# A change to a kernel

A Trainium2 kernel in raw Bass. Each change is traced through the code before it is run; then its result is given, and at the end why.

## The inputs

From the reference program:

~~~python
D_MODEL = 1024
BATCH = 1
SEQ = 512
DEPTH = 2
CHUNK = 64
Q_BLOCK = 128
N_MIXERS = 3
D_FF = 2816
EPS = 1e-6
A_HEADS = 8
A_KV_HEADS = 2
A_GROUP = A_HEADS // A_KV_HEADS
A_HEAD_DIM = 128
IDX_HEADS = 8
IDX_DIM = 64
TOPK_MAX = 256
A_SIZES = (A_HEADS * A_HEAD_DIM, A_KV_HEADS * A_HEAD_DIM, A_KV_HEADS * A_HEAD_DIM, IDX_HEADS * IDX_DIM, IDX_DIM, IDX_HEADS)
B_HEADS = 8
B_HEAD_DIM = 128
B_SIZES = (B_HEADS * B_HEAD_DIM, B_HEADS * B_HEAD_DIM, B_HEADS * B_HEAD_DIM, B_HEADS, B_HEADS * B_HEAD_DIM)
C_HEADS = 4
C_KEY_DIM = D_MODEL // 2
C_VAL_DIM = D_MODEL
C_HK = C_KEY_DIM // C_HEADS
C_HV = C_VAL_DIM // C_HEADS
C_GATE_RANK = 16
C_GATE_TAU = 16.0
C_SIZES = (C_KEY_DIM, C_KEY_DIM, C_VAL_DIM, C_VAL_DIM, C_GATE_RANK)
N_A = len(range(0, DEPTH, N_MIXERS))
N_B = len(range(1, DEPTH, N_MIXERS))
N_C = len(range(2, DEPTH, N_MIXERS))
kernel_name = "hybrid_dsa_fox_gla_macaron_adaln"
_drawn_inputs = setup_inputs
def setup_inputs(seed: int = 0) -> dict:
    key = jax.random.key(seed)
    ks = jax.random.split(key, 24)
    nrm = lambda k, shape, s: jax.random.normal(k, shape, jnp.float32) * s
    D = D_MODEL
    return {
        "x": nrm(ks[0], (BATCH, SEQ, D), 1.0),
        "c": nrm(ks[1], (BATCH, D), 1.0),
        "mod_w": nrm(ks[2], (DEPTH, D, 9 * D), 0.5 * D ** -0.5),
        "mod_b": nrm(ks[3], (DEPTH, 9 * D), 0.02),
        "ffn1_w_gu": nrm(ks[4], (DEPTH, D, 2 * D_FF), D ** -0.5),
        "ffn1_w_down": nrm(ks[5], (DEPTH, D_FF, D), D_FF ** -0.5),
        "ffn2_w_gu": nrm(ks[6], (DEPTH, D, 2 * D_FF), D ** -0.5),
        "ffn2_w_down": nrm(ks[7], (DEPTH, D_FF, D), D_FF ** -0.5),
        "post_gain": 1.0 + nrm(ks[8], (DEPTH, D), 0.02),
        "dsa_w_in": nrm(ks[9], (N_A, D, sum(A_SIZES)), D ** -0.5),
        "dsa_q_gain": 1.0 + nrm(ks[10], (N_A, A_HEAD_DIM), 0.02),
        "dsa_k_gain": 1.0 + nrm(ks[11], (N_A, A_HEAD_DIM), 0.02),
        "dsa_w_out": nrm(ks[12], (N_A, A_HEADS * A_HEAD_DIM, D), (A_HEADS * A_HEAD_DIM) ** -0.5),
        "fox_w_in": nrm(ks[13], (N_B, D, sum(B_SIZES)), D ** -0.5),
        "fox_f_bias": jax.random.uniform(ks[14], (N_B, B_HEADS), jnp.float32, 1.0, 4.0),
        "fox_q_gain": 1.0 + nrm(ks[15], (N_B, B_HEAD_DIM), 0.02),
        "fox_k_gain": 1.0 + nrm(ks[16], (N_B, B_HEAD_DIM), 0.02),
        "fox_w_out": nrm(ks[17], (N_B, B_HEADS * B_HEAD_DIM, D), (B_HEADS * B_HEAD_DIM) ** -0.5),
        "gla_w_in": nrm(ks[18], (N_C, D, sum(C_SIZES)), D ** -0.5),
        "gla_w_gate_up": nrm(ks[19], (N_C, C_GATE_RANK, C_KEY_DIM), C_GATE_RANK ** -0.5),
        "gla_b_gate": nrm(ks[20], (N_C, C_KEY_DIM), 0.1),
        "gla_o_gain": 1.0 + nrm(ks[21], (N_C, C_HV), 0.02),
        "gla_w_out": nrm(ks[22], (N_C, C_VAL_DIM, D), C_VAL_DIM ** -0.5),
    }
def setup_inputs(seed=0):
    import zlib
    import numpy as np
    out = dict(_drawn_inputs(seed))
    spreads = {}
    factors = {'dsa_q_gain': 8.0, 'dsa_k_gain': 8.0, 'fox_q_gain': 21.596, 'fox_k_gain': 8.0}
    for name, (base, spread) in spreads.items():
        noise = np.random.default_rng([zlib.crc32(name.encode()), seed]).standard_normal(out[name].shape)
        drawn = base * np.exp(spread * noise) if base else spread * noise
        out[name] = __import__('jax').numpy.asarray(drawn.astype(out[name].dtype))
    for name, factor in factors.items():
        out[name] = (out[name] * factor).astype(out[name].dtype)
    return out
~~~

## The kernel

This version passes the check below. Parts that the changes do not touch are left out, as marked.

~~~python
from contextlib import ExitStack
import concourse.bass as bass
from concourse import mybir
from concourse.alu_op_type import AluOpType as ALU
F32 = mybir.dt.float32
F32R = mybir.dt.float32r
BF16 = mybir.dt.bfloat16
ACT = mybir.ActivationFunctionType
P = 128
D = 1024
SEQ = 512
KT = D // P
NB = SEQ // P
D_FF = 2816
FF_TILES = D_FF // P
THIRDS = [(0, 8), (8, 8), (16, FF_TILES - 16)]
EPS = 1e-6
HEADS = 8
KV_HEADS = 2
GROUP = HEADS // KV_HEADS
HD = 128
IDX_HEADS = 8
IDX_DIM = 64
CHUNK = 64
EARLY = 6
TOPK = 128
MASKED = -1e30
OUTSIDE = -2e38
TAKEN = -3e38
RING = 4
MOD_COLS = 9 * D // P
MOD_FIRST = 2 * KT
MOD_SLOTS = 5
MOD_RING = 4
MOD_SEMS = 5
NCOL = 2 * MOD_COLS + 2 * KT + 5
GAIN_AT = 2 * MOD_COLS
HEAD_AT = GAIN_AT + 2 * KT
BOFF = [0, 128, 384, 768]
KEYS = 1280
TOFF = [0, 512, 896, 1152]
FFN_UNITS = 2 * FF_TILES + 3 * KT
DSA_UNITS = 5 + 2 * KV_HEADS + HEADS + KT
FOX_UNITS = 1 + 4 * HEADS + KT
FFN_BASE = [0, FFN_UNITS + DSA_UNITS, 2 * FFN_UNITS + DSA_UNITS, 3 * FFN_UNITS + DSA_UNITS + FOX_UNITS]
DSA_BASE = FFN_UNITS
FOX_BASE = 3 * FFN_UNITS + DSA_UNITS
UNITS = 4 * FFN_UNITS + DSA_UNITS + FOX_UNITS
def first_tile(t):
    return KT * (1 - t % 2) + t // 2
AHEAD_UNITS = [base + q for base in (DSA_BASE, FFN_BASE[1], FFN_BASE[2], FOX_BASE, FFN_BASE[3]) for q in range(2)]
AHEAD_ST = [1, 1, 2, 2, 3, 3, 5, 5, 6, 6]
AHEAD_OF = [range(0, 4), range(4, 6), range(6, 10), range(0)]
AHEAD_DOWN = {0: (0, 1, 3), 1: (0, 1, 5), 2: (0, 1, 6), 3: (0, 1, 7), 4: (1, 1, 2), 5: (1, 1, 6), 6: (2, 1, 2), 7: (2, 1, 3), 8: (2, 1, 5), 9: (2, 1, 6)}
FFN_TILES = [MOD_FIRST, MOD_FIRST + 48, MOD_FIRST + 96, 2 * MOD_COLS]
def third_units(f, t):
    base = FFN_BASE[f] + sum(2 * THIRDS[u][1] + KT for u in range(t))
    return base, base + 2 * THIRDS[t][1]
# ... lines 59 to 68 stand in the diff
              [(0, 0, n) for n in (3, 3, 3, 4, 4, 4)] + [(0, 1, d) for d in (0, 0, 0, 1, 1, 1, 2, 2, 2, 3, 3, 3, 4, 4, 5, 5, 6, 6, 7, 7)]
# ... lines 70 to 76 stand in the diff
PRODUCTS = 7
GROUP_OF = ((0, 2), (2, 4), (4, 6), (6, 7))
def first_sum(f):
    return min(a for a in SUM_PAIRS if a >= FFN_BASE[f])
def rank(s):
    return s + (PRODUCTS - 2) * sum(a < s for a in SUM_PAIRS)
def summed(s):
    return s in SUM_PAIRS or s - 1 in SUM_PAIRS
def third_start(s):
    return max(third_units(f, t)[0] for f in range(4) for t in range(3) if third_units(f, t)[0] <= s)
def split_free(s):
    if not summed(s - RING):
        return rank(s - RING) + 1
    last = max(a for a in SUM_PAIRS if a < s)
    return rank(last) + GROUP_OF[s - last - 2][1]
def group_free(s, g):
    if s - 2 in SUM_PAIRS:
        return rank(s - 2) + GROUP_OF[g][1]
    return rank(s - RING + g) + 1
def raw_free(s):
    a = s - RING
    if not summed(a):
        return rank(a) + 1
    return rank(a) + 6 if a in SUM_PAIRS else rank(a - 1) + PRODUCTS
def dot_at(m):
    return m % 3 + 1, 2 * (m // 6) + m % 2
def turned_before(J):
    return 3 * min(J, HEADS) + NB * max(J - HEADS, 0)
def build(nc, xt, cvec, columns, mod_t, w_units, out):
    ctx = ExitStack()
    with ctx:
        def sb(name, shape, dt=F32):
            return ctx.enter_context(nc.sbuf_tensor(name, shape, dt))
        def sem(name):
            return ctx.enter_context(nc.semaphore(name))
        wraw = sb("wraw", [P, RING, KT, P])
        whi = sb("whi", [P, RING, KT, P], F32R)
        wlo = sb("wlo", [P, RING, KT, P], F32R)
        xT = sb("xT", [P, KT, SEQ])
        h_hi = sb("h_hi", [P, KT, SEQ], F32R)
        h_lo = sb("h_lo", [P, KT, SEQ], F32R)
        hid_hi = sb("hid_hi", [P, KT, SEQ], F32R)
        hid_lo = sb("hid_lo", [P, KT, SEQ], F32R)
        mod_tile = sb("mod_tile", [P, D])
        cond = sb("cond", [P, D])
        act_tmp = sb("act_tmp", [P, 2, SEQ])
        dve_tmp = sb("dve_tmp", [P, 2, SEQ])
        sq = sb("sq", [P, 2, SEQ])
        ssum = sb("ssum", [P, SEQ])
        ident = sb("ident", [P, P])
        gain_scale = sb("gain_scale", [P, KT])
        gain_sums = sb("gain_sums", [P, NB])
        ident_r = sb("ident_r", [P, P], F32R)
        ident_b = sb("ident_b", [P, P], BF16)
        causal = sb("causal", [P, P], BF16)
        ones = sb("ones", [P, P])
        masked_col = sb("masked_col", [P, 1])
        minus_half = sb("minus_half", [P, NB * HEADS])
        modc = sb("modc", [P, 2 * MOD_COLS])
        cols = sb("cols", [P, NCOL])
        gate = sb("gate", [P, KT])
        shift_out = sb("shift_out", [P, 4])
        kgain = sb("kgain", [P, 2])
        var = sb("var", [P, 2, NB * HEADS])
        rstd = sb("rstd", [P, 2, NB * HEADS])
        root = sb("root", [P, 2, 2, 2 * NB], F32R)
        rowmax = sb("rowmax", [P, 4, NB])
        negmax = sb("negmax", [P, 4, NB])
        rowsum = sb("rowsum", [P, 4, NB])
        rowinv = sb("rowinv", [P, 4, NB])
        iw = sb("iw", [P, NB * 8])
        top8 = sb("top8", [P, 8])
        deviation = sb("deviation", [P, NB])
        mix = sb("mix", [P, 4 * SEQ + 2 * KEYS + 4 * NB * P], F32R)
        def mixed(at, n):
            return mix[:, at:at + n]
        qk = mixed(0, 4 * SEQ).rearrange("p (t n) -> p t n", t=4)
        pt_hi, pt_lo = mixed(4 * SEQ, KEYS), mixed(4 * SEQ + KEYS, KEYS)
        v_hi, v_lo = (mixed(4 * SEQ + 2 * KEYS + n * 2 * NB * P, 2 * NB * P)
                      .rearrange("p (g b n) -> p g b n", g=2, b=NB) for n in range(2))
        t_hi, t_lo = ([mixed(D * (3 * n + m), D).rearrange("p (k n) -> p k n", k=4) for m in range(3)] for n in range(2))
        ARENA = 6400
        arena = sb("arena", [P, ARENA])
        def piece(at, n):
            return arena[:, at:at + n]
        mod_slot = [piece(D * n, D) for n in (4, 5)] + [mod_tile[:, :]] + [tile.rearrange("p a n -> p (a n)") for tile in (act_tmp, sq)]
        ring_slot = [mod_tile[:, :]] + [piece(n * D, D) for n in (2, 3, 4)]
        late_slot = [piece(0, D), piece(D, D), mod_tile[:, :], piece(2 * D, D)]
        def late_first(t):
            return FFN_TILES[2] if t >= FFN_TILES[2] else FFN_TILES[1] + KT
        def late_place(t):
            m = t - late_first(t)
            return m % 3 if m < 6 else (m - 6) % 4
        front_slot = late_slot + [piece(4 * D, D), piece(5 * D, D)]
        def front_place(t):
# ... lines 172 to 179 stand in the diff
        def tile_slot(t):
            if t < MOD_FIRST:
                return mod_slot[t % MOD_SLOTS]
            if FFN_TILES[1] <= t < FFN_TILES[1] + KT:
                return ring_slot[t % MOD_RING]
            return late_slot[late_place(t)] if t >= FFN_TILES[1] else front_slot[front_place(t)]
        gains = cols[:, GAIN_AT:GAIN_AT + 2 * KT]
        f_bias = cols[0:HEADS, HEAD_AT + 4:HEAD_AT + 5]
        def modulation(st):
            v, layer, which = NORM[st]
            base = MOD_COLS * layer + 3 * KT * which
            return v, base, gain_scale if st == 3 else modc[:, base + KT:base + 2 * KT]
        def shift_at(st, u):
            n = u + (2 if st in (2, 6) else 0)
            return shift_out[:, n:n + 1]
        def ahead(a):
            return piece(3 * D, D) if a in AHEAD_OF[1] else piece(a % 2 * D, D)
        def wsum(u, two):
            return piece(12 * SEQ + u * P, P) if two else mod_tile[:, u * P:(u + 1) * P]
        def head_gain(n):
            return cols[:, HEAD_AT + n:HEAD_AT + n + 1]
        mask = piece(0, KEYS)
        ik_hi, ik_lo = hid_hi[:, 4, :], hid_lo[:, 4, :]
        relu = piece(2304, 4 * SEQ).rearrange("p (t n) -> p t n", t=4)
        ikx = piece(4352, SEQ)
        ikd = piece(4864, SEQ)
        dsa_k = piece(5376, 2 * SEQ).rearrange("p (t n) -> p t n", t=2)
        dsa_vT = (piece(1280, SEQ), dve_tmp[:, 0, :])
        dsa_S = [piece(KEYS * (1 + n), KEYS) for n in range(4)]
        gain_sum, gain_sq = piece(0, SEQ), piece(SEQ, 2 * SEQ).rearrange("p (t n) -> p t n", t=2)
        fox_qk = piece(0, 2 * SEQ).rearrange("p (t n) -> p t n", t=2)
        fox_vT = piece(1024, SEQ)
        fox_sig = piece(1536, 2 * SEQ).rearrange("p (t n) -> p t n", t=2)
        fox_nb = piece(2560, 2 * SEQ).rearrange("p (t n) -> p t n", t=2)
        fox_S = [piece(3584, KEYS), piece(4864, KEYS)]
        cum = piece(4864, SEQ)
        fox_kb, dsa_kb = sq[:, 1, :], pt_lo[:, 0:KV_HEADS * SEQ].bitcast(F32)
        full = piece(0, KT * SEQ).rearrange("p (k n) -> p k n", k=KT)
        wcomb = piece(KT * SEQ, 4 * SEQ).rearrange("p (w k n) -> p w k n", w=4, k=4)
        one_keep, two_keep = sq[:, 0, 0:HALF], sq[:, 0, HALF:SEQ]
        three_keep, five_keep = sq[:, 1, 0:HALF], sq[:, 1, HALF:SEQ]
        ups = ssum[:, :]
        first, second = slice(0, HALF), slice(HALF, SEQ)
        low_k, high_k = slice(0, 4), slice(4, KT)
        b11, b12 = full[:, low_k, first], full[:, low_k, second]
        b21, b22 = full[:, high_k, first], full[:, high_k, second]
        T_DIFF = ((b11, b12, b11), (b12, b22, b12), (b22, b22, b11), (b21, b21, b22))
        T_SPLIT = ((b11, t_hi[0], t_lo[0]), (b12, t_hi[1], t_lo[1]), (b22, t_hi[2], t_lo[2]),
                   (b21, h_hi[:, low_k, second], h_lo[:, low_k, second]))
        MOVING = ((h_hi[:, low_k, first], h_lo[:, low_k, first]), (h_hi[:, high_k, first], h_lo[:, high_k, first]),
                  (t_hi[2], t_lo[2]), (t_hi[0], t_lo[0]), (t_hi[1], t_lo[1]),
# ... lines 231 to 238 stand in the diff
            return bank[x][:, first], bank[z][:, first], bank[z + 1][:, first], low[:, z:z + 2, first]
        def weight_group(s, g):
            if g == 0:
                return wraw[:, s % RING, :, :]
            if g == 3:
                return wraw[:, (s + 1) % RING, high_k, :]
            return wcomb[:, 2 * g - 2:2 * g, :, :].rearrange("p w k n -> p (w k) n")
        def split_group(tile, s, g):
            return tile[:, (third_start(s) + g) % RING, low_k if g == 3 else slice(0, KT), :]
        def by_block(ap):
            return ap.rearrange("q (b p) -> q b p", b=NB)
        def from_row(ap):
            return ap.rearrange("q (p b) -> q b p", b=NB)
        low = ctx.enter_context(nc.psum_tensor("bank012345", [P, 6, SEQ], F32))
        high = [ctx.enter_context(nc.psum_tensor(f"bank{i}", [P, SEQ], F32)) for i in (6, 7)]
        bank = [low[:, n, :] for n in range(6)] + [b[:, :] for b in high]
        cond_wide = low[:, 4:6, :].rearrange("p a n -> p (a n)")
        S_BANK, T_BANK, KV_BANK, STAT, RB, MODB, OB, VB = (4, 5), (6, 2), (2, 3), 3, 6, 5, 7, 4
        V_BANK, FOX_STAT = (6, 1), 5
        DOT_BANK = (2, 3, 4, 5, 6, 7)
        DSA_S_AT = ((4, 0), (4, P), (5, 0), (0, 0))
        DSA_OUT, DSA_OB = (0, 4, 5, 6, 0, 4, 3, 0), (7, 1)
        FOX_S_BANK, FOX_VB, FOX_OUT = (4, 5, 6, 2), 3, (0, 1, 4, 3, 0, 1, 4, 3)
        OUT_BANK = {2: DSA_OUT, 6: FOX_OUT}
        EARLY_BANK = {1: (4, 2), 4: (4, 2)}
        SHIFT_BANK = 5
        FFN_ST = {1: 2, 2: 3, 3: 6}
        SUM_ST = [FFN_ST[f] for f in SUM_FFN if f]
        NORM = {1: (1, 0, 1), 2: (2, 0, 2), 3: (3, 1, 0), 5: (4, 1, 1), 6: (5, 1, 2)}
        LAST_RB = (RB, VB)
        RB_BEFORE = {1: 2, 2: 3, 3: 4, 4: 6, 5: 7}
        TURNS = [(0, 1, 6), (1, 2, 2), (2, 4, 3)]
        raw_in = [sem(f"raw_in{s}") for s in range(RING)]
        hi_ready, lo_ready, unit_done, evicted = sem("hi_ready"), sem("lo_ready"), sem("unit_done"), sem("evicted")
        x_in = [sem(f"x_in{k}") for k in range(KT)]
        c_in, cols_in, const_ready, bf_ready, one_added = (
            sem("c_in"), sem("cols_in"), sem("const_ready"), sem("bf_ready"), sem("one_added"))
        silu_ready, cond_spread, cond_kept, first_added = (
            sem("silu_ready"), sem("cond_spread"), sem("cond_kept"), sem("first_added"))
        first_in = [sem(f"first_in{s}") for s in range(MOD_SLOTS)]
        ring_in = [sem(f"ring_in{s}") for s in range(MOD_SEMS)]
        mod_done, h_full = sem("mod_done"), sem("h_full")
        sq_ready, ssum_added, stat_done = sem("sq_ready"), sem("ssum_added"), sem("stat_done")
        var_ready, rstd_ready, root_ready, rb_ready = sem("var_ready"), sem("rstd_ready"), sem("root_ready"), sem("rb_ready")
        normed, h_rounded, h_ready = sem("normed"), sem("h_rounded"), sem("h_ready")
        act_out, hid_rounded, hid_ready = sem("act_out"), sem("hid_rounded"), sem("hid_ready")
        posted = sem("posted")
        shift_ready, early_rounded, early_ready, early_used = (
            sem("shift_ready"), sem("early_rounded"), sem("early_ready"), sem("early_used"))
        rb_kept, early_scaled, early_gated = sem("rb_kept"), sem("early_scaled"), sem("early_gated")
        gained = sem("gained")
        ahead_in = [sem("ahead_in0"), sem("ahead_in1")]
        shift_summed = sem("shift_summed")
        linked = sem("linked")
        iq_rounded, ik_rounded, ik_split = sem("iq_rounded"), sem("ik_rounded"), sem("ik_split")
        iw_ready = sem("iw_ready")
        ik_spread, iw_turned, dots_done, relu_ready, relu_used = (
            sem("ik_spread"), sem("iw_turned"), sem("dots_done"), sem("relu_ready"), sem("relu_used"))
        qk_sq, qk_stat, k_ready = sem("qk_sq"), sem("qk_stat"), sem("k_ready")
        root_out, root_in, cum_out = sem("root_out"), sem("root_in"), sem("cum_out")
        nb_in = [sem("nb_in0"), sem("nb_in1")]
        v_turned, v_rounded, v_ready = sem("v_turned"), sem("v_rounded"), sem("v_ready")
        q_rounded, q_split, qk_normed, qk_rounded = sem("q_rounded"), sem("q_split"), sem("qk_normed"), sem("qk_rounded")
        s_done, masked, negmax_ready, exp_done, p_ready = (
            sem("s_done"), sem("masked"), sem("negmax_ready"), sem("exp_done"), sem("p_ready"))
        p_turned, pt_rounded, pt_ready = sem("p_turned"), sem("pt_rounded"), sem("pt_ready")
        inverted, pv_done, gated = sem("inverted"), sem("pv_done"), sem("gated")
        fox_turned, fox_rounded, fox_split = sem("fox_turned"), sem("fox_rounded"), sem("fox_split")
        fz_ready, ls_ready, cum_ready = sem("fz_ready"), sem("ls_ready"), sem("cum_ready")
        scaled = sem("scaled")
        gsq_ready, gsum_added = sem("gsq_ready"), sem("gsum_added")
        stored, deviation_ready = sem("stored"), sem("deviation_ready")
        h_whole, t_diffed, t_rounded, t_split = sem("h_whole"), sem("t_diffed"), sem("t_rounded"), sem("t_split")
        w_combined, one_kept, two_kept = sem("w_combined"), sem("one_kept"), sem("two_kept")
        three_kept, five_kept, up_kept = sem("three_kept"), sem("five_kept"), sem("up_kept")
        gates_added, up_added = sem("gates_added"), sem("up_added")
        k_roots = nc.dram_tensor("k_roots", (HEADS + KV_HEADS, SEQ), F32).ap()
        cum_rows = nc.dram_tensor("cum_rows", (HEADS, SEQ), F32).ap()
        block = ctx.enter_context(nc.Block())
        def ahead_first(a):
# ... lines 319 to 333 left out
        def _(sp):
# ... lines 335 to 338 left out
            def first_mod(t):
                if t >= MOD_SLOTS:
                    sp.wait_ge(mod_done, t - MOD_SLOTS + 1)
# ... lines 342 to 356 left out
            for t in range(4, MOD_FIRST):
                first_mod(t)
            for f in range(4):
                for t, (f0, k) in enumerate(THIRDS):
                    up, down = third_units(f, t)
                    for s in range(max(up, RING), down):
# ... lines 363 to 369 left out
                        if t == 2 and s == up + (2, None, 1, None)[f] if f in (0, 2) else False:
                            sp.wait_ge(mod_done, FFN_TILES[f + 1])
# ... lines 372 to 391 left out
        def _(pool):
# ... lines 393 to 401 left out
            def fetch_front(t):
                pool.wait_ge(mod_done, front_free(t))
                if t == MOD_FIRST + FIRST_EARLY + 3:
                    pool.wait_ge(t_split, 3)
                if t == MOD_FIRST + FIRST_PAIRS + 3:
                    pool.wait_ge(t_split, 4)
                pool.dma_start(tile_slot(t), mod_t[t, :, :]).then_inc(ring_in[(t - MOD_FIRST) % MOD_SEMS], 16)
            def fetch(t):
# ... lines 410 to 412 left out
                pool.wait_ge(mod_done, max(t - (0 if m == 0 else 2 if 3 <= m < n + 3 else MOD_RING - 1), MOD_FIRST))
                if m in (0, n + 3):
                    pool.wait_ge(t_split, 4 * sum(t >= FFN_TILES[f] for f in (1, 2)) + (4 if m else 3))
                pool.dma_start(tile_slot(t), mod_t[t, :, :]).then_inc(ring_in[(t - MOD_FIRST) % MOD_SEMS], 16)
# ... lines 417 to 515 left out
        def _(act):
# ... lines 517 to 616 left out
            def ffn(f, st):
                for t, (f0, k) in enumerate(THIRDS):
# ... lines 619 to 652 left out
                    if f in SUM_FFN:
# ... lines 654 to 656 left out
                        for n in range(0, PLAIN_PAIRS[f][t], 2):
                            up_body(up + 2 * n, 0, n, f > 0 and t == n == 0)
                            if t == 0:
                                for m in T_ROUND_AT[f].get(n, ()):
                                    if m == 3 and PLAIN_PAIRS[f][t] < k:
                                        group_hi(up + 2 * PLAIN_PAIRS[f][t], 3)
                                    round_t(f, m)
                        for tile in range(PLAIN_PAIRS[f][t], k):
                            sum_pair(up + 2 * tile, tile, t == 0 and tile == PLAIN_PAIRS[f][t])
# ... lines 666 to 757 left out
            act.wait_ge(mod_done, MOD_FIRST)
# ... lines 759 to 857 left out
                    act.activation(pt_hi[:, TOFF[t0]:TOFF[t0] + w], bank[at][:, 0:w], ACT.Copy)\
                        .then_inc(fox_rounded, 1)
            def fox_output(j):
                act.wait_ge(gated, j + 1)
                act.activation(hid_hi[:, j, :], dve_tmp[:, 1, :], ACT.Copy).then_inc(hid_rounded, 1)
            def fox_scale(j):
                if j >= 2:
                    act.wait_ge(fox_turned, 3 * (j - 1))
                for b, at in enumerate(FOX_S_BANK):
                    w = (b + 1) * P
                    act.wait_ge(s_done, NB * (HEADS + j) + b + 1)
                    act.activation(fox_S[j % 2][:, BOFF[b]:BOFF[b] + w], bank[at][:, 0:w], ACT.Copy,
                                   scale=rstd[:, (9 + j) % 2, b:b + 1]).then_inc(scaled, 1)
            for j in range(HEADS):
                n = U + 1 + 4 * j
                if j:
                    act.wait_ge(unit_done, rank(n) + 1)
                    act.wait_ge(qk_stat, 9 + j)
                    act.activation(act_tmp[:, 0, :], bank[n % 2], ACT.Square).then_inc(qk_sq, 1)
                    hi(n + 4)
                    act.wait_ge(evicted, n + 1)
                    act.activation(qk[:, 0, :], fox_qk[:, 0, :], ACT.Copy).then_inc(qk_rounded, 1)
                act.wait_ge(unit_done, rank(n) + 2)
                act.activation(act_tmp[:, 1, :], bank[(n + 1) % 2], ACT.Square).then_inc(qk_sq, 1)
                if j:
                    fox_rounds(j - 1)
                else:
                    act.wait_ge(early_scaled, 2)
                    act.activation(act_tmp[:, 0, :], sq[:, 1, :], ACT.Square, bias=shift_out[:, 1:2], scale=1.0)\
                        .then_inc(qk_sq, 1)
                    act.wait_ge(evicted, U + 1)
                    act.activation(qk[:, 0, :], fox_qk[:, 0, :], ACT.Copy).then_inc(qk_rounded, 1)
                hi(n + 5)
                if j == 0:
                    act.wait_ge(fz_ready, 1)
                    act.activation(z_small, z_small, ACT.Exp).then_inc(ls_ready, 1)
                    act.wait_ge(ls_ready, 1)
                    act.activation(z_small, z_small, ACT.Ln, bias=ones[0:HEADS, 0:1], scale=1.0).then_inc(ls_ready, 1)
                if j:
                    fox_output(j - 1)
                act.wait_ge(unit_done, rank(n) + 3)
                act.wait_ge(evicted, n + 2)
                if j:
                    act.activation(fox_vT, bank[n % 2], ACT.Copy).then_inc(evicted, 1)
                hi(n + 6)
                act.wait_ge(qk_normed, 3 + j)
                act.activation(qk[:, 1, :], fox_qk[:, 1, :], ACT.Copy).then_inc(qk_rounded, 1)
                act.wait_ge(v_turned, 3 + j)
                act.activation(v_hi[:, j % 2, :, :], bank[FOX_VB], ACT.Copy).then_inc(v_rounded, 1)
                act.wait_ge(unit_done, rank(n) + 4)
                act.activation(fox_sig[:, j % 2, :], bank[(n + 1) % 2], ACT.Sigmoid).then_inc(evicted, 1)
                fox_scale(j)
                for b in range(NB):
                    exps(HEADS + j, fox_S, b)
                hi(n + 7)
            fox_rounds(HEADS - 1)
            fox_output(HEADS - 1)
            down_stats(U + 33, 5 + 1)
            round_h(6, FFN_BASE[3])
            ffn(3, 7)
        @block.vector
        def _(dve):
            links = [0]
            def link(ins):
                links[0] += 1
                ins.then_inc(linked, 1)
                dve.wait_ge(linked, links[0])
            def lo(s, i=0):
                if s >= UNITS:
                    return
                dve.wait_ge(hi_ready, rank(s) + 1 + RING * i)
                dve.tensor_tensor(wlo[:, s % RING, :, :], wraw[:, s % RING, :, :], whi[:, s % RING, :, :].bitcast(F32),
                                  ALU.subtract).then_inc(lo_ready, 1)
            def group_lo(s, g):
                dve.wait_ge(hi_ready, rank(s) + GROUP_OF[g][1])
                dve.tensor_tensor(split_group(wlo, s, g), weight_group(s, g), split_group(whi, s, g).bitcast(F32),
                                  ALU.subtract).then_inc(lo_ready, GROUP_OF[g][1] - GROUP_OF[g][0])
            def next_lo(s, g):
                if s + 2 in SUM_PAIRS:
                    group_lo(s + 2, g)
# ... lines 938 to 943 stand in the diff
                    dve.wait_ge(lo_ready, rank(SUM_PAIRS[n - 1]) + GROUP_OF[2][1])
                dve.wait_ge(raw_in[g], 16 * (s // RING + 1))
                dve.wait_ge(raw_in[u], 16 * ((s + 1) // RING + 1))
                dve.tensor_tensor(wcomb[:, 1, :, :], a21, a22, ALU.add).then_inc(w_combined, 1)
                dve.tensor_tensor(wcomb[:, 2, :, :], a11, a21, ALU.subtract)
                dve.wait_ge(w_combined, 4 * n + 1)
                dve.tensor_tensor(wcomb[:, 0, :, :], wcomb[:, 1, :, :], a11, ALU.subtract).then_inc(w_combined, 1)
                dve.wait_ge(w_combined, 4 * n + 2)
                dve.tensor_tensor(wcomb[:, 3, :, :], a12, wcomb[:, 0, :, :], ALU.subtract).then_inc(w_combined, 2)
            def diff_t(f, m):
                dst, a, b = T_DIFF[m]
                i = SUM_FFN.index(f)
                if f:
                    dve.wait_ge(h_whole, KT * (i - 1) + (KT if m else KT // 2))
                else:
                    dve.wait_ge(h_ready, KT)
                if m:
                    dve.wait_ge(t_diffed, 4 * i + m)
                dve.tensor_tensor(dst, a, b, ALU.subtract).then_inc(t_diffed, 1)
            def split_t(f, m):
                src, hi_, dst = T_SPLIT[m]
                dve.wait_ge(t_rounded, 4 * SUM_FFN.index(f) + m + 1)
                dve.tensor_tensor(dst, src, hi_.bitcast(F32), ALU.subtract).then_inc(t_split, 1)
            def hid_rest(tile, rounded):
                dve.wait_ge(hid_rounded, rounded)
                dve.tensor_tensor(hid_lo[:, tile, :], dve_tmp[:, tile % 2, :], hid_hi[:, tile, :].bitcast(F32), ALU.subtract)\
                    .then_inc(hid_ready, 1)
            def sum_pair(s, tile, outs, rounded):
                n, j, q = SUM_PAIRS.index(s), rank(s), tile % 2
                zw = sum_banks(s)[3]
                if s + 2 in SUM_PAIRS:
                    combine(s + 2)
                if s - 2 in SUM_PAIRS:
                    hid_rest(tile - 1, rounded - 1)
                next_lo(s, 0)
                next_lo(s, 1)
                dve.wait_ge(five_kept, n + 1)
                dve.wait_ge(three_kept, n + 1)
                dve.tensor_tensor(ups[:, second], three_keep, five_keep, ALU.add).then_inc(up_added, 1)
                dve.wait_ge(two_kept, n + 1)
                dve.wait_ge(unit_done, j + 6)
                dve.tensor_tensor(act_tmp[:, q, :].rearrange("p (t n) -> p t n", t=2), zw,
                                  sq[:, 0, :].rearrange("p (t n) -> p t n", t=2), ALU.add).then_inc(gates_added, 1)
                next_lo(s, 2)
                dve.wait_ge(act_out, outs)
                dve.wait_ge(up_kept, n + 1)
                dve.wait_ge(up_added, n + 1)
                dve.tensor_tensor(dve_tmp[:, q, :], act_tmp[:, q, :], ups, ALU.mult).then_inc(evicted, 2)
                next_lo(s, 3)
                if s + 2 not in SUM_PAIRS:
                    hid_rest(tile, rounded)
            def mod_column(t):
                if t < MOD_FIRST:
                    col = first_tile(t)
                    dve.wait_ge(first_in[t % MOD_SLOTS], 16 * (t // MOD_SLOTS + 1))
                else:
                    col = t
                    dve.wait_ge(ring_in[(t - MOD_FIRST) % MOD_SEMS], 16 * ((t - MOD_FIRST) // MOD_SEMS + 1))
                src = tile_slot(t)
                dve.tensor_tensor_reduce(out=src, in0=src, in1=cond_wide if t < MOD_FIRST else cond[:, :],
                                         scale=1.0, scalar=cols[:, col:col + 1],
                                         op0=ALU.mult, op1=ALU.add, accum_out=modc[:, col:col + 1])\
                    .then_inc(mod_done, 1)
            def add_sq(st, d):
                if 1 <= d:
                    dve.wait_ge(sq_ready, KT * SUMS_BEFORE[st] + d + 1)
                    if d >= 2:
                        dve.wait_ge(ssum_added, 7 * (SUMS_BEFORE[st] - 1) + d - 1)
                    dve.tensor_tensor(ssum[:, :], ssum[:, :], sq[:, d % 2, :], ALU.add).then_inc(ssum_added, 1)
            def split_roots(j, n):
                dve.wait_ge(rstd_ready, j + 1)
                link(dve.tensor_copy(root[:, j % 2, 0, 0:n], rstd[:, j % 2, 0:n]))
                dve.tensor_tensor(root[:, j % 2, 1, 0:n], rstd[:, j % 2, 0:n], root[:, j % 2, 0, 0:n].bitcast(F32),
                                  ALU.subtract).then_inc(root_ready, 1)
            def spread_rstd(st):
                j = NORM_JOB[st]
                dve.wait_ge(stat_done, SUMS_BEFORE[st] + 1)
                dve.tensor_scalar(var[:, j % 2, 0:NB], bank[OB][:, 0:NB], 1.0 / D, EPS, ALU.mult, ALU.add)\
                    .then_inc(var_ready, 1)
                if st in NORM:
# ... lines 1024 to 1098 left out
            def prepare(st):
                v, base, _ = modulation(st)
                dve.wait_ge(mod_done, base + 2 * KT)
# ... lines 1102 to 1106 left out
            def shift_sum(a):
                _, base, _ = modulation(AHEAD_ST[a])
                src = ahead(a).rearrange("p (k n) -> p k n", k=KT)
                dve.wait_ge(mod_done, base + KT)
# ... lines 1111 to 1172 left out
            def make_gate(layer, which):
                base = MOD_COLS * layer + 3 * KT * which + 2 * KT
                dve.wait_ge(mod_done, base + KT)
# ... lines 1176 to 1209 left out
            def ffn(f, st):
                for t, (f0, k) in enumerate(THIRDS):
# ... lines 1212 to 1217 left out
                    for n in range(k):
# ... lines 1219 to 1243 left out
                        if f in SUM_FFN and t == 0:
                            if n == PLAIN_PAIRS[f][t] - 1 < k - 1:
# ... lines 1246 to 1249 left out
                            for m in T_SPLIT_AT[f].get(n, ()):
# ... lines 1251 to 1336 left out
            def first_norm(k):
                dve.wait_ge(mod_done, 2 * k + 2)
# ... lines 1339 to 1463 left out
            dve.wait_ge(mod_done, 6 * KT)
# ... lines 1465 to 1567 left out
            dve.wait_ge(mod_done, MOD_COLS + 6 * KT)
# ... lines 1569 to 1572 left out
        def _(pe):
# ... lines 1574 to 1703 left out
            def ffn(f, st=None):
                v = NORM[st][0] if f else None
                for t, (f0, k) in enumerate(THIRDS):
# ... lines 1707 to 1714 left out
                    if f in SUM_FFN:
                        for n in range(0, PLAIN_PAIRS[f][t], 2):
# ... lines 1717 to 1722 left out
                        for n in range(PLAIN_PAIRS[f][t], k):
                            sum_pair(up + 2 * n, f if up + 2 * n == first_sum(f) else None)
# ... lines 1725 to 2118 left out
~~~

## The check

Each version is built for the chip and then run in the instruction-level simulator with its race detector on. The run must end, and the outputs must be finite and agree with the reference within bounds. A version can fail by a data race, a semaphore race, a deadlock, NaN or inf, wrong values, a read of memory that it has not written, or a refusal by the build. The simulator fills memory that was never written with NaN and refuses most reads of bytes that still belong to an earlier tile. The race detector takes semaphore waits and drains, with what follows from them, as order. Queue order serves between TensorE's matmuls and transposes, except in the row-tile case below; on another engine it does not order a compute instruction's write after an earlier compute instruction's read, whatever the distance. It also counts as data races, when nothing orders them, two engines on one PSUM bank and 32-partition quadrant, reads included; two matmuls from different row tiles of one tiling mode into one bank and quadrant; and two Pool instructions in which different Q7 cores both read or both write the same 16 partitions, the cores being counted from each operand's start partition. A wait on an engine's compute instruction covers its earlier compute instructions. Most reads of SBUF or PSUM bytes last written under another tensor's name are refused, padding included.

## Change 1, to the kernel above

~~~diff
--- before.py
+++ after.py
@@ -59,10 +59,10 @@
 HALF = SEQ // 2
 WHOLE = KT // 2
 LAST_DOWN = third_units(3, 2)[1]
-FIRST_EARLY, FIRST_PAIRS = 6, 25
-MOD_PLACES = [[(0, 0, n) for n in (0, 0, 0, 1, 2, 2, 3, 3, 3, 3, 4, 4, 4, 4, 5, 5, 5, 5, 6, 6, 6, 6, 7, 7, 7)]
-              + [(0, 1, d) for d in (0, 0, 1, 1, 2, 2, 2, 3, 3, 3, 4, 4, 5, 6, 7)]
-              + [(1, 1, d) for d in (0, 0, 0, 1, 1, 1, 2, 2)],
+FIRST_EARLY, FIRST_SHARED, FIRST_PAIRS = 6, 12, 18
+MOD_PLACES = [[(0, 0, n) for n in (0, 0, 0, 1, 2, 2, 2, 3, 3, 3, 3, 3, 4, 4, 4, 5, 5, 5)]
+              + [(0, 1, d) for d in (0, 0, 0, 1, 1, 1, 2, 2, 2, 3, 3, 3, 4, 4, 5, 5, 6, 6, 7, 7)]
+              + [(1, 1, d) for d in (0, 0, 0, 1, 1, 1, 2, 2, 4, 4)],
               [None] * KT + [(0, 0, n) for n in (3, 3, 3, 4, 4, 4)]
               + [(0, 1, d) for d in (0, 0, 0, 1, 1, 1, 2, 2, 2, 3, 3, 3, 4, 4, 5, 5, 6, 6, 7, 7)]
               + [(1, 1, d) for d in (0, 0, 0, 1, 1, 1, 2, 3, 3, 4, 5, 5, 7, 7)],
@@ -70,7 +70,7 @@
               + [(1, 1, d) for d in (0, 0, 0, 1, 1, 1)], []]
 def mod_tiles(f, t, part, n):
     return [FFN_TILES[f] + m for m, place in enumerate(MOD_PLACES[f]) if place == (t, part, n)]
-PLAIN_PAIRS = {0: (8, 0, 0), 1: (6, 0, 0), 2: (6, 0, 0), 3: (4, 0, 0)}
+PLAIN_PAIRS = {0: (6, 0, 0), 1: (6, 0, 0), 2: (6, 0, 0), 3: (4, 0, 0)}
 SUM_FFN = tuple(PLAIN_PAIRS)
 SUM_PAIRS = [third_units(f, t)[0] + 2 * n for f in SUM_FFN for t in range(3)
              for n in range(PLAIN_PAIRS[f][t], THIRDS[t][1])]
@@ -172,8 +172,10 @@
             m = t - MOD_FIRST
             if m < FIRST_EARLY:
                 return (4, 5, 2)[m % 3]
+            if m < FIRST_SHARED:
+                return (4, 5, 2, 0, 1)[(m - FIRST_EARLY) % 5]
             if m < FIRST_PAIRS:
-                return (4, 5, 2, 0, 1)[(m - FIRST_EARLY) % 5]
+                return (0, 1, 2)[(m - FIRST_SHARED) % 3]
             return (0, 1, 2, 3)[(m - FIRST_PAIRS) % 4]
         def front_free(t):
             return max([u + 1 for u in range(MOD_FIRST, t) if front_place(u) == front_place(t)], default=MOD_FIRST)
@@ -231,8 +233,8 @@
                   (h_hi[:, high_k, second], h_lo[:, high_k, second]),
                   (h_hi[:, low_k, second], h_lo[:, low_k, second]))
         MOVING_SUM = (0, 0, 3, 1, 2, 0, 4)
-        T_ROUND_AT = {0: {0: (0, 1, 2), 6: (3,)}, 1: {0: (0, 1, 2), 4: (3,)}, 2: {0: (0, 1, 2), 4: (3,)}, 3: {0: (0, 1, 2), 2: (3,)}}
-        T_SPLIT_AT = {0: {2: (0, 1, 2), 7: (3,)}, 1: {1: (0, 1), 2: (2,), 5: (3,)}, 2: {1: (0, 1), 2: (2,), 5: (3,)}, 3: {1: (0, 1, 2), 3: (3,)}}
+        T_ROUND_AT = {0: {0: (0, 1, 2), 4: (3,)}, 1: {0: (0, 1, 2), 4: (3,)}, 2: {0: (0, 1, 2), 4: (3,)}, 3: {0: (0, 1, 2), 2: (3,)}}
+        T_SPLIT_AT = {0: {2: (0, 1, 2), 5: (3,)}, 1: {1: (0, 1), 2: (2,), 5: (3,)}, 2: {1: (0, 1), 2: (2,), 5: (3,)}, 3: {1: (0, 1, 2), 3: (3,)}}
         POSTS_AT = {0: (0,), 2: (1, 2, 3), 3: (4, 5, 6, 7)}
         def sum_banks(s):
             z, x = s % 4, (4, 5, 5, 0)[s % 4]
@@ -938,6 +940,8 @@
                 else:
                     lo(s + 2 + g)
             def combine(s):
+                if s == first_sum(0):
+                    dve.wait_ge(mod_done, MOD_FIRST + FIRST_SHARED)
                 n, g, u = SUM_PAIRS.index(s), s % RING, (s + 1) % RING
                 a11, a12, a21, a22 = wraw[:, g, low_k, :], wraw[:, g, high_k, :], wraw[:, u, low_k, :], wraw[:, u, high_k, :]
                 if n:
~~~

### Trace

1. The diff in order.
- `FIRST_SHARED = 12` is added and `FIRST_PAIRS` goes from 25 to 18. `MOD_PLACES[0]` is redistributed.
- `PLAIN_PAIRS[0]` goes from 8 to 6 in third 0, so `SUM_PAIRS` gains 12 and 14.
- `front_place` changes arena slots for tiles m = 12 and up.
- `T_ROUND_AT[0]` and `T_SPLIT_AT[0]` move step 3 to n = 4 and n = 5.
- `combine` waits on `mod_done` for the first sum of ffn 0.

2. Tile count. The old list for f = 0 has 25+15+8 = 48 entries and the new one 18+20+10 = 48. `FFN_TILES[1] - FFN_TILES[0]` is 48, so every tile keeps one place. New places: m0-2 at n=0, m3 at n=1, m4-6 at n=2, m7-11 at n=3, m12-14 at n=4, m15-17 at n=5, m18-37 over the downs of third 0, m38-47 over the downs of third 1. None falls in sum pairs n = 6 and 7.

3. Slots. For m0-5 they are 4,5,2,4,5,2; for m6-11 they are 4,5,2,0,1,4; for m12-17 they are 0,1,2,0,1,2; from m18 they are 0,1,2,3 in rotation. Slots 4 and 5 are arena 4096..6143, which is exactly `wcomb = piece(KT * SEQ, 4 * SEQ)`. The last users are m11 (slot 4) and m7 (slot 5). Can `combine(12)` write wcomb while a mod column still uses it? The added `dve.wait_ge(mod_done, MOD_FIRST + FIRST_SHARED)` waits for 28, the count after m11. `mod_column` raises it by one on completion of the instruction that reads and writes the slot. The overlap is closed.

4. Could that wait hang, since VectorE raises `mod_done` itself? m11 is issued at n = 3. The first combine, `combine(12)`, is called at n = 4, in lines that are left out. The call at n = 4 comes after n = 3, so the count is reachable. Inside `sum_pair`, `combine(s + 2)` for s = 12 gives 14, not `first_sum(0)`, so the wait is not repeated.

5. Fetches against the `full` matrix. Slots 0 and 1 cover b11 and b12, free once t_split reaches 3 (the subtraction for m=2 reads b11 and precedes its split). The first tile in slot 0 is m9 = FIRST_EARLY + 3, where the pool waits for 3. Slot 3 (2048..3071) holds b21 and b22 rows; its first tile is m21 = FIRST_PAIRS + 3, with (21-18)%4 = 3, where the pool waits for 4. Both tests still name the right tile. Splits 0-2 are at n=2 and m9 is used at n=3; split 3 is at n=5 and m21 is used at down 1. No cycle appears.

6. Slot reuse and semaphores. `front_free` computes the last earlier user: m12 waits for m9, m14 for m8, m15 for m12, m18 for m15, m22 for m18. The DMA semaphores rotate by five, so tile m must not be in flight with m-5. m9: m8 waited for m5, so m4 is done. m10: m5 is done by the same wait. m11 waits for m6 itself. m12 waits for m9, past m7. m17 waits for m14, past m12. m21 has no earlier user, but m20 waited for m17, past m16. m25 waits for m21. No two increments of one semaphore overlap; the Trainium skill asks for one semaphore per in-flight slot, and this holds.

7. End of the front sequence. m44 to m47 are at slots 2,3,0,1. The following ring tiles 64, 65 go to mod_tile and piece(2D); their last users are tiles 60 and 61. The printed wait in `fetch` with MOD_RING - 1 gives 61 for tile 64 and 62 for tile 65, which covers both, if those tiles use that branch; lines 410 to 412 are left out. The last mod tiles now run at (1,1,4) in pieces 0 and D, where ahead units 0 and 1 are loaded. Could an ahead load overwrite m46 or m47? The SP line waits `mod_done` for FFN_TILES[1] = 64 at third 2, unit up+2. VectorE reaches down 4 of third 1 with units all before that one, so the wait is met without a cycle. The load lines themselves are left out.

8. Modulation counts. `make_gate(0, 0)` waits for 24, which is m7, issued at n=3. `shift_sum(0)` waits for 32 (m15), and `shift_sum(2)` for base 48 + 8 = 56 (m39), issued at down 0 of third 1. All sit before the ahead places.

9. Weight rings at the new boundary. `third_start(12)` is 0, so split groups 0-3 use slots 0-3. `group_free(12, g)` is rank(8+g)+1, and units 8..11 hold slots 0..3. Matches. For s = 14, `s - 2 in SUM_PAIRS` gives rank(12) plus the group end. For unit 16, `split_free` has last = 14 and group 0; for unit 19 group 3, end 7. Raw: `raw_free(16)` is rank(12)+6 and `raw_free(17)` rank(12)+7. Consistent with the seven products.

10. Round and split of T 3. The rounding overwrites h_hi[:, low_k, second] while plain pairs may read it. Only n = 0..5 are plain now; ScalarE does step 3 in the trip of n = 4 and VectorE splits at n = 5, the same positions as f = 1 and 2 with their six plain pairs. `group_hi(up + 12, 3)` now precedes it for f = 0, since 6 < 8. `round_t` is left out, so whether it waits for TensorE cannot be read.

11. PSUM. For s = 12, z = 0 and x = 4, so banks 4, 0, 1; for s = 14, z = 2 and x = 5, banks 5, 2, 3. Could banks 0 and 1 still be read for plain units 8 and 9? In f = 1 the first sum is 93+12 = 105, z = 1, banks 5, 1, 2, so plain banks are taken there as well. The TensorE wait lies in left-out lines; the question stays open. VectorE's earlier `cond_wide` reads of banks 4 and 5 belong to tiles below 16; the group low splits that TensorE needs follow them on VectorE and come after `mod_done` of 28.

12. Rounding error: ffn 0 already used the seven-product form in thirds 1 and 2, with hi/lo splits, so two more pairs stay in the same error class.

13. Weighing. No printed line yields a fault. The riskiest new access is `combine(12)` writing wcomb over slots 4 and 5, closed by the added `mod_done` wait for 28. The residual risks are the unseen TensorE bank wait at s = 12, which would be a data race, and the unseen `round_t` wait. The forecast is a pass.

Verdict before the run: it passes the check (chance of passing: 74 in 100).

### Result

The version deadlocked.

~~~text
DeadlockException: Deadlock detected!
simulate(): machine quiescent with 9 timeline(s) still parked — deadlock:
  Core 0: DVE waits for SP, SP waits for DVE.
  Core 0: DVE is stuck at I-5470 (TensorTensor, kernel.py:1116): ahead_in0 (Sem159) is 0 and must be >= 16. SP I-187 (DMACopy, kernel.py:348) would add 16, but SP is stuck at it; 4 more instructions would add to it.
  Core 0: SP is stuck at I-187 (DMACopy, kernel.py:348): mod_done (Sem135) is 62 and must be >= 64. DVE I-22783 (ISA, kernel.py:1007) would add 1, but comes 12 instructions after I-5470, where DVE is stuck; 81 more instructions would add to it.
  Core 0: ACT is stuck at I-1739 (EventSemaphore, just before kernel.py:534): w_combined (Sem213) is 40 and must be >= 42. DVE I-5478 (TensorTensor, kernel.py:951) would add 1, but comes 4 instructions after I-5470, where DVE is stuck; 167 more instructions would add to it.
  Core 0: PE is stuck at I-11160 (EventSemaphore, just before kernel.py:1648): evicted (Sem107) is 44 and must be >= 46. ACT I-2081 (Activation, kernel.py:782) would add 1, but comes 212 instructions after I-1739, where ACT is stuck; 227 more instructions would add to it.
  Core 0: PL is stuck at I-939 (TensorTensor, kernel.py:421): var_ready (Sem140) is 1 and must be >= 2. DVE I-5749 (TensorScalarPtr, kernel.py:1025) would add 1, but comes 185 instructions after I-
~~~

## Trying a fix

VectorE waits for `ahead_in0` at 16; SP, whose DMA would raise it, waits for `mod_done` at 64 and sees 62. With `MOD_FIRST` = 16, 62 leaves m46 and m47 outstanding. The change places exactly these two at (1, 1, 4), but `AHEAD_DOWN[0]` is (0, 1, 3), likely ffn 0, third 1, down 3. VectorE therefore needs the ahead load before the columns that permit it. Step 7 asked only whether the load came too early. The SP wait protects the arena slots of m46 and m47, so it must stay at `FFN_TILES[1]`. A repair must finish all 48 columns before down 3. Moving the two places to down 2, where the earlier version ended its list, does so without moving the ahead work. In ffn 2 the last place is (1, 1, 1), before `AHEAD_DOWN[6]` = (2, 1, 2).

~~~diff
--- before.py
+++ after.py
@@ -63,5 +63,5 @@
 MOD_PLACES = [[(0, 0, n) for n in (0, 0, 0, 1, 2, 2, 2, 3, 3, 3, 3, 3, 4, 4, 4, 5, 5, 5)]
               + [(0, 1, d) for d in (0, 0, 0, 1, 1, 1, 2, 2, 2, 3, 3, 3, 4, 4, 5, 5, 6, 6, 7, 7)]
-              + [(1, 1, d) for d in (0, 0, 0, 1, 1, 1, 2, 2, 4, 4)],
+              + [(1, 1, d) for d in (0, 0, 0, 1, 1, 1, 2, 2, 2, 2)],
               [None] * KT + [(0, 0, n) for n in (3, 3, 3, 4, 4, 4)]
               + [(0, 1, d) for d in (0, 0, 0, 1, 1, 1, 2, 2, 2, 3, 3, 3, 4, 4, 5, 5, 6, 6, 7, 7)]
~~~

The list keeps 18 + 20 + 10 = 48 places in order, so tile numbers, slots and semaphore turns stay. VectorE now raises `mod_done` to 64 at down 2, SP can issue the load, and `ahead_in0` follows. Four columns at one down use the four rotating slots, and their fetches wait only for earlier columns. A PSUM or rounding race at the new sum pairs, in left-out code, could still have been hidden, but the run got past those pairs. Chance of passing: 85 in 100.

The patched version passed the check.

The pass confirms that finishing all 48 columns by down 2 breaks the cycle; the patched version was not run on a chip. The patch cures the fault and gives up spreading m46 and m47 to down 4. Two readings in the try are off. The trace did more than "asked only": it claimed the wait met "without a cycle". And unit 0 alone, in piece 0, needs 63; 64 serves piece D, so "A repair must finish all 48 columns before down 3" is too strong: while unit 0 keeps the wait for 64, they must come before its `shift_sum`. Reading `AHEAD_DOWN` as third 1 rests on left-out lines; the message itself shows that the wait on `ahead_in0` comes 12 instructions before the next column that raises `mod_done`.

## Why change 1 failed

The deciding rule comes from the code and the message: one engine's queue issues in order, so a count that it must raise cannot come after a wait that needs the count. The original list ended third 1 with `2, 2`, which kept the last column ahead of down 3. A chip would hang too (not run); the Trainium skill's "Debugging Trainium Hangs" names unsatisfiable semaphore waits as a cause.

The trace in hindsight. Step 7 went wrong. It found the right tiles and the SP wait, then closed the point with "VectorE reaches down 4 of third 1 with units all before that one, so the wait is met without a cycle". That only asked whether the weight units allow down 4. It assumed that nothing on VectorE before down 4 needs the load. `AHEAD_DOWN` is printed, with unit 0 at `(0, 1, 3)`, and `shift_sum` takes `src = ahead(a)`. Setting that 3 beside the new `4, 4` would have shown the danger.

Step 8 counted 24, 32 and 56 correctly, but ended "All sit before the ahead places". That holds for the modulation columns it counts, not for the 64 that lets the ahead tile load. Step 13's "No printed line yields a fault" falls with step 7. The slot and semaphore counts of steps 3 and 6 hold.

To carry over. When a schedule list is moved later, find every wait on a count that it raises, then the consumer of what that wait releases. If the same in-order engine both consumes it and raises the count, the entry that brings the count to the awaited value must come before the consumer.
